# A change to a kernel

A Trainium2 kernel in Tile for eight cores. Each change is traced through the code before it is run; then its result is given, and at the end why.

## The inputs

From the reference program:

~~~python
D_MODEL = 1024
BATCH = 1
SEQ = 512
DEPTH = 1
N_HEADS_A = 8
HEAD_DIM_A = 64
N_IDX_HEADS = 16
IDX_DIM = 64
TOPK_MAX = 256
N_HEADS_B = 8
QK_NOPE_DIM = 64
QK_ROPE_DIM = 32
V_DIM_B = 64
Q_LORA = 384
KV_LORA = 256
D_MIX = N_HEADS_A * HEAD_DIM_A + N_HEADS_B * V_DIM_B
D_FF = 2816
ROPE_THETA = 10000.0
EPS = 1e-6
Q_BLOCK = 128
PROJ_SIZES = (
    N_HEADS_A * HEAD_DIM_A,
    HEAD_DIM_A,
    HEAD_DIM_A,
    N_IDX_HEADS * IDX_DIM,
    IDX_DIM,
    N_IDX_HEADS,
    Q_LORA,
    KV_LORA,
    QK_ROPE_DIM,
)
D_PROJ = sum(PROJ_SIZES)
kernel_name = "hybrid_dsa_mla_macaron"
_drawn_inputs = setup_float32
def setup_float32(seed: int = 0) -> dict:
    key = jax.random.key(0)
    ks = jax.random.split(key, 20)
    def w(k, shape, fan_in):
        return jax.random.normal(k, shape, jnp.float32) * (fan_in ** -0.5)
    def gain(k, shape):
        return 1.0 + 0.1 * jax.random.normal(k, shape, jnp.float32)
    L = DEPTH
    return {
        "x": jax.random.normal(ks[0], (BATCH, SEQ, D_MODEL), jnp.float32),
        "g_ffn1": gain(ks[1], (L, D_MODEL)),
        "w1_gate": w(ks[2], (L, D_MODEL, D_FF), D_MODEL),
        "w1_up": w(ks[3], (L, D_MODEL, D_FF), D_MODEL),
        "w1_down": w(ks[4], (L, D_FF, D_MODEL), D_FF),
        "g_mix": gain(ks[5], (L, D_MODEL)),
        "w_in": w(ks[6], (L, D_MODEL, D_PROJ), D_MODEL),
        "g_q_lat": gain(ks[7], (L, Q_LORA)),
        "g_kv_lat": gain(ks[8], (L, KV_LORA)),
        "w_uq": w(ks[9], (L, Q_LORA, N_HEADS_B * (QK_NOPE_DIM + QK_ROPE_DIM)), Q_LORA),
        "w_ukv": w(ks[10], (L, KV_LORA, N_HEADS_B * (QK_NOPE_DIM + V_DIM_B)), KV_LORA),
        "w_out": w(ks[11], (L, D_MIX, D_MODEL), D_MIX),
        "g_ffn2": gain(ks[12], (L, D_MODEL)),
        "w2_gate": w(ks[13], (L, D_MODEL, D_FF), D_MODEL),
        "w2_up": w(ks[14], (L, D_MODEL, D_FF), D_MODEL),
        "w2_down": w(ks[15], (L, D_FF, D_MODEL), D_FF),
        "g_final": gain(ks[16], (D_MODEL,)),
    }
def setup_float32(seed=0):
    import zlib
    import numpy as np
    out = dict(_drawn_inputs(seed))
    spreads = {}
    factors = {'g_q_lat': 5.571, 'g_kv_lat': 3.918, 'g_ffn2': 3.705}
    for name, (base, spread) in spreads.items():
        noise = np.random.default_rng([zlib.crc32(name.encode()), seed]).standard_normal(out[name].shape)
        drawn = base * np.exp(spread * noise) if base else spread * noise
        out[name] = __import__('jax').numpy.asarray(drawn.astype(out[name].dtype))
    for name, factor in factors.items():
        out[name] = (out[name] * factor).astype(out[name].dtype)
    return out
def setup_inputs():
    return {k: jnp.asarray(v).astype(jnp.bfloat16) for k, v in setup_float32(0).items()}
~~~

## The kernel

This version passes the check below. Parts that the changes do not touch are left out, as marked.

~~~python
import numpy as np
import concourse.bass as bass
from concourse import mybir
from concourse.replica_groups import get_hbm_peer
F32 = mybir.dt.float32
F16 = mybir.dt.float16
BF16 = mybir.dt.bfloat16
ALU = mybir.AluOpType
ACTF = mybir.ActivationFunctionType
AX = mybir.AxisListType
NEG = -1.0e30
EPS = 1e-6
ALLC = ("core_a", "core_b", "hbm")
def input_shard_spec():
    return {
        "w1_gate": (None, None, ALLC),
        "w1_up": (None, None, ALLC),
        "w1_down": (None, ALLC, None),
        "w_uq": (None, None, ALLC),
        "w_ukv": (None, None, ALLC),
    }
def _np_bf16():
    import ml_dtypes
    return ml_dtypes.bfloat16
def _rope_np(dim):
    pos = np.arange(512, dtype=np.float32)
    inv = (10000.0 ** (-np.arange(0, dim, 2, dtype=np.float32) / dim)).astype(np.float32)
    ang = pos[:, None] * inv[None, :]
    return np.cos(ang), np.sin(ang)
def _tables():
    c64, s64 = _rope_np(64)
    c32, s32 = _rope_np(32)
# ... lines 33 to 45 left out
def kernel(tc, ins, outs):
    nc = tc.nc
    PE, DVE, ACT, POOL, SP = nc.tensor, nc.vector, nc.scalar, nc.gpsimd, nc.sync
    GR = [list(range(8))]
# ... lines 50 to 59 left out
    with ExitStack() as es:
# ... lines 61 to 67 left out
        KB = S0 + 25088
        def bt(shape, dt, off, name, bufs=1):
            return big.tile(shape, dt, name=name, offset=off, bufs=bufs)
        WO = S0 + 8704
        XD = D0 + 45056
# ... lines 73 to 89 left out
        recv = bt([128, 4, 1024], BF16, U0 + 35840, "recv")
        def rsqrt(dst, src, p0=0, p1=128):
            n = src.free_size()
            return POOL.tensor_tensor(dst, src, mhalf[p0:p1, 0:n], ALU.pow)
        loads = []
        def dep(a, b, sync=True):
            kind = mybir.DependencyClass.Sync if sync else mybir.DependencyClass.NoSync
            tc.add_manual_dep(a.ins, b.ins.name, mybir.DependencyInfo(kind, mybir.DependencyReason.DATA), reason="order")
        queue = []
        def ld(out, in_, depth=4, after=None, small=False):
            ins_ = SP.dma_start(out=out, in_=in_)
            if after is not None:
                dep(ins_, after)
            if queue:
                dep(ins_, queue[-1], False)
            queue.append(ins_)
            if not small:
                if len(loads) >= depth:
                    dep(ins_, loads[-depth])
                loads.append(ins_)
            return ins_
        def P(shape=(128, 512), dt=F32, tag="mm", bufs=5, name="pm"):
            return ps.tile(list(shape), dt, tag=tag, bufs=bufs, name=name)
        c16t = sb.tile([128, 256], F16, name="c16t")
        cbt = sb.tile([128, 384], BF16, name="cbt")
        ext = sb.tile([128, 8, 8, 16], BF16, name="ext")
        extf = ext[:].rearrange("p i h a -> p (i h a)")
        p2t = sb.tile([128, 128], F32, name="p2t")
        tab = sb.tile([128, 115], F16, name="tab")
        mask = sb.tile([128, 384], BF16, name="mask")
        g1r = sb.tile([8, 128], BF16, name="g1r")
        gfin = sb.tile([128, 512], BF16, name="gfin")
        gq = sb.tile([64, 384], BF16, name="gq")
        gkv = sb.tile([128, 256], BF16, name="gkv")
        w_first = []
        def warm(n, after=None, wz=extf, sync=True, d_=None, tag="sc"):
            if d_ is None:
                d_ = ps.tile([128, 512], F32, tag=tag, bufs={"sc": 1, "tp": 2, "mm": 5}[tag], name="dummy")
            m_ = None
            for i_ in range(n):
                m_ = PE.matmul(d_[:], lhsT=wz[:, 0:128], rhs=wz[:, 0:512], start=True, stop=True)
                if i_ == 0:
                    w_first.append(m_)
                if after is not None and i_ == 0:
                    dep(m_, after, sync)
            return m_
        mhalf = sb.tile([128, 4], F32, name="mhalf")
# ... lines 137 to 149 left out
        ld(g1r[:], ins["g_ffn1"][0].rearrange("(k p) -> k p", p=128), small=True)
        def ld_w1(w, nm):
            for q in range(2):
                ld(w[:, 4 * q:4 * q + 4, :], ins[nm][0].rearrange("(k p) f -> p k f", p=128)[:, 4 * q:4 * q + 4, :], depth=99)
# ... lines 154 to 161 left out
        gr16 = sb.tile([16, 128], BF16, name="gr16")
# ... lines 163 to 169 left out
        ]
        gsrc = gsrc[0] if len(gsrc.shape) == 2 else gsrc
        bcast = [(gq[:], ins["g_q_lat"][0].partition_broadcast(64)), (gkv[64:128, :], ins["g_kv_lat"][0].partition_broadcast(64))]
        bcast += [(gfin[64 * h:64 * h + 64, :], gsrc[512 * h:512 * h + 512].partition_broadcast(64)) for h in range(2)]
# ... lines 174 to 180 left out
        dn_v = ins["w2_down"][0].rearrange("(j p) d -> p j d", p=128)
        def gu_pieces(i, t, c):
            if c == 2:
                return [(t[:, 4 * q:4 * q + 4, :], gu_v[i][:, 4 * q:4 * q + 4, bass.ds(odd * 1408 + 896, 512)]) for q in range(2)]
            return [(t[:, h, 4 * q:4 * q + 4, :], gu_v[i][:, 4 * q:4 * q + 4, 1408 * h + 448 * c:1408 * h + 448 * c + 448])
                    for h in range(2) for q in range(2)]
        gate = sum([gu_pieces(0, w2g[c], c) for c in range(3)], [])
        def ld_gate(n, after=None):
            for _ in range(n):
                ld(*gate.pop(0), after=after)
                after = None
        g1T = sb.tile([128, 8], F32, name="g1T")
        g1rb = sb.tile([8, 128], F16, name="g1rb")
# ... lines 194 to 197 left out
        junk = sb.tile([128, 1024], BF16, name="junk")
        junk2 = bt([128, 1024], BF16, WO + 2048, "junk2")
        warm(8, None, zero)
        dgs = []
        warm_z = zero
# ... lines 203 to 205 left out
        def prep(b):
            ms = sb.tile([128, 1], F32, name="ms", bufs=4)
            rs1 = sb.tile([128, 1], F32, name="rs1", bufs=4)
            msb = sb.tile([128, 1], F32, name="msb", bufs=4)
            sq_ = ACT.activation(junk[:, 0:512], xt[:, b, 0:512], ACTF.Square, scale=1.0 / 32.0, accum_out=ms[:])
            ttr_ = DVE.tensor_tensor_reduce(junk2[:, 0:512], xt[:, b, 512:1024], xt[:, b, 512:1024], 1.0 / 1024.0, EPS, ALU.mult, ALU.add, msb[:])
            if b > 1:
                dep(ttr_, evs[1][0], False)
                dep(sq_, evs[1][1], False)
            ttrs.append(ttr_)
            msa.append(DVE.tensor_tensor(ms[:], ms[:], msb[:], ALU.add))
            pows.append(rsqrt(rs1[:], ms[:]))
            dgx = bt([128, 128], F16, WO + 4096, "dgx", bufs=4)
            dgs.append(DVE.tensor_scalar(dgx[:], identF, rs1[:], None, ALU.mult))
            for q in range(2):
                tpx = P((128, 4, 128), name="tpx")
                for k in range(4):
                    mt_ = PE.matmul(tpx[:, k, :], lhsT=xt[:, b, 512 * q + 128 * k:512 * q + 128 * k + 128], rhs=dgx[:], start=True, stop=True)
                if q == 0:
                    e0 = DVE.tensor_tensor(hT[:, 0:4, 128 * b:128 * b + 128], tpx[:],
                                      g1T[:, 0:4].unsqueeze(2).to_broadcast([128, 4, 128]), ALU.mult)
                else:
                    for k in range(4):
                        e1 = ACT.activation(hT[:, 4 + k, 128 * b:128 * b + 128], tpx[:, k, :], ACTF.Copy, scale=g1T[:, 4 + k:5 + k])
            evs.append((e0, e1))
            if b < 2:
                warm(1 + 2 * b, mt_, zero, False)
        prep(0)
        prep(1)
        for h in range(2):
            POOL.tensor_tensor(pair16[:, 64 * h:64 * h + 64], identF[:, 0:64], identF[:, 64:128], ALU.add)
        p2_i = POOL.tensor_copy(p2t[:], pair16)
        dep(ttrs[1], msa[0], False)
# ... lines 239 to 242 left out
        pgs = {}
        def gu_mm(half, ft, wi_):
            m = fsz[ft]
            if wi_ == 0:
                pgs[ft] = P(name="pg")
            pg = pgs[ft]
            w, o = ((w1g, 0), (w1u, 256))[wi_]
            for k in range(8):
                PE.matmul(pg[0:m, o:o + 256], lhsT=w[:, k, 128 * ft:128 * ft + m],
                          rhs=hT[:, k, 256 * half:256 * half + 256], start=(k == 0), stop=(k == 7))
        def gu_act(half, ft):
            m = fsz[ft]
            pg = pgs[ft]
            sil = bt([128, 256], F32, WO, "sil", bufs=2)
            i_ = ACT.activation(sil[0:m, :], pg[0:m, 0:256], ACTF.Silu)
            DVE.tensor_tensor(act1[0:m, ft, 256 * half:256 * half + 256], sil[0:m, :], pg[0:m, 256:512], ALU.mult)
            return i_
        def gu(half, ft):
            gu_mm(half, ft, 0)
            gu_mm(half, ft, 1)
            return gu_act(half, ft)
        def send(b, o):
            incs.append((cc.sems[len(incs)], b, o, cc.remote_dma_broadcast_einops(
                recv[:, b, o], ysb[:, b, o], remote_sem=cc.sems[len(incs)], rearrange="R (S a) c -> S (R a) c", sizes={"S": 8})))
        def down(b):
            for dh in range(2):
                pd = P(name="pd")
                for ft in range(3):
                    m = fsz[ft]
                    mm_ = PE.matmul(pd[:], lhsT=act1[0:m, ft, 128 * b:128 * b + 128],
                              rhs=w1d[0:m, ft, 512 * dh:512 * dh + 512], start=(ft == 0), stop=(ft == 2))
                if dh == 0:
                    ACT.copy(ysb[:, b, 0:512], pd[:])
                elif b < 3:
                    ev_ = DVE.tensor_copy(ysb[:, b, 512:1024], pd[:])
                else:
                    ev_ = ACT.copy(ysb[:, b, 512:1024], pd[:])
                if b == 3:
                    send(b, slice(512 * dh, 512 * dh + 512))
            if b < 3:
                send(b, slice(0, 1024))
# ... lines 284 to 289 left out
        q16 = sb.tile([128, 16], BF16, name="q16")
        for i in range(8):
            (POOL.tensor_copy if i == 0 else lambda o, x: POOL.tensor_tensor(o, o, x, ALU.add))(q16[:], identF[:, 16 * i:16 * i + 16])
        POOL.memset(cbt[:, 128:384], 0.0)
        srb = sb.tile([128, 4, 64], BF16, name="srb")
        POOL.memset(srb[:], 0.0)
        for b in range(4):
            POOL.tensor_scalar(cbt[:, 128 + 80 * b:144 + 80 * b], q16[:], 0.5, None, ALU.mult)
            POOL.tensor_copy(srb[:, b, 16 * b:16 * b + 16], tab[:, 98:114])
        POOL.tensor_copy(ext[:], identB.rearrange("p (i a) -> p i a", a=16).unsqueeze(2).to_broadcast([128, 8, 8, 16]))
# ... lines 300 to 315 left out
        gr16f = sb.tile([16, 128], F16, name="gr16f")
# ... lines 317 to 319 left out
        gT16 = sb.tile([128, 16], F32, name="gT16")
        ACT.copy(gT16[:], g16p[:])
        for b in range(4):
            for dh in range(2):
                m_ = PE.matmul(pr[64 * dh:64 * dh + 64, :], lhsT=srb[:, b, :], rhs=xt[:, b, 512 * dh:512 * dh + 512], start=(b == 0), stop=False,
                               skip_group_check=True)
                dep(m_, last_mm, False)
        tcol = sb.tile([128, 2], F32, name="tcol")
        DVE.tensor_copy(tcol[:, 0:1], tab[:, 97:98])
        DVE.tensor_copy(tcol[:, 1:2], tab[:, 114:115])
        ones = sb.tile([1, 128], F16, name="ones")
        POOL.memset(ones[:], 1.0)
        pm = P((128, 256), tag="tp", bufs=2, name="pm")
        dep(PE.matmul(pm[:], lhsT=ones[:], rhs=krow[:], start=True, stop=True), m_, False)
        DVE.tensor_scalar(mask[:, 128:384], pm[:], tcol[:, 0:1], NEG, ALU.is_gt, ALU.mult)
        DVE.tensor_scalar(mask[:, 0:128], pm[:, 0:128], tcol[:, 1:2], -NEG, ALU.is_gt, ALU.mult)
        for b in range(4):
            for dh in range(2):
                pr_l = PE.matmul(pr[64 * dh:64 * dh + 64, :], lhsT=cbt[:, 128 + 64 * b:192 + 64 * b],
                          rhs=recv[:, b, 512 * dh:512 * dh + 512], start=False, stop=(b == 3), skip_group_check=True)
        x1 = sb.tile([128, 512], F32, name="x1")
        ld_gate(2)
        for q in range(2):
            ld(wqa[:, 4 * q:4 * q + 4, :], win[:, 4 * q:4 * q + 4, 0:512], after=last_down if q == 0 else None)
        wuq0 = bt([128, 288], BF16, S0 + 2048, "wuq0")
        ld(wuq0[:], ins["w_uq"][0].rearrange("(p k) f -> p (k f)", p=128), small=True)
        ld(wukv[:], ins["w_ukv"][0].rearrange("(p k) f -> p k f", p=128), small=True)
        ld(allrope[64:128, :], rope_d[:, :], small=True)
        for b_ in bcast:
            ld(*b_, small=True)
        t_, v_ = gate.pop(0)
        gate[0:0] = [(t_[:, 2 * i:2 * i + 2, :], v_[:, 2 * i:2 * i + 2, :]) for i in range(2)]
        ld_gate(1)
        def stats(src, k, nm, pre=1.0):
            s_ = sb.tile([128, 3], F32, name=nm + "s")
            POOL.memset(s_[:, 2:3], 0.5 * EPS / (k * k))
            for i in range(2):
                o = slice(256 * i, 256 * i + 256)
                ACT.activation(junk[:, o], src[:, o], ACTF.Square, scale=pre / (32.0 * k), accum_out=s_[:, i:i + 1])
            pp = P((128, 3), F32, tag="tp", bufs=2, name=nm + "p")
            PE.matmul(pp[:], lhsT=p2t[:], rhs=s_[:], start=True, stop=True)
            r_ = sb.tile([128, 1], F32, name=nm + "r")
            DVE.tensor_reduce(r_[:], pp[:], axis=AX.X, op=ALU.add)
            rsqrt(r_[:], r_[:])
            return r_
        tr_last = []
        def transpose4(src, g0, dt, nm, n_warm=0, wtag="sc"):
            dsts = []
            gv = gT16[:, g0:g0 + 8].rearrange("p (h j) -> p j h", h=2)
            for i in range(2):
                tp_ = P((128, 2, 128), dt, name=nm + "tp")
                for j in range(2):
                    t_ = PE.transpose(tp_[:, j, :], src[:, 256 * i + 128 * j:256 * i + 128 * j + 128], identF if dt == F16 else identB)
                if n_warm and i == 1:
                    warm(n_warm, t_, sync=False, tag=wtag)
                dst = sb.tile([128, 2, 128], dt, name=nm + str(i))
                DVE.tensor_tensor(dst[:].rearrange("p j (h t) -> p j h t", h=2), tp_[:].rearrange("p j (h t) -> p j h t", h=2),
                                  gv[:, 2 * i:2 * i + 2, :].unsqueeze(3).to_broadcast([128, 2, 2, 64]), ALU.mult)
                dsts.append(dst)
            tr_last[:] = [t_]
            return dsts
        HS = 64.0
        hm = sb.tile([128, 512], F16, name="hm")
        for i in range(2):
            DVE.tensor_scalar(hm[:, 256 * i:256 * i + 256], pr[:, 256 * i:256 * i + 256], 1.0 / HS, None, ALU.mult)
        hmT = transpose4(hm, 0, F16, "hmT", 2)
        rm = stats(hm, HS, "nm", HS)
        ACT.copy(x1[:], pr[:])
        def hk(hT_, k):
            return hT_[(k % 4) // 2][:, k % 2, 64 * (k // 4):64 * (k // 4) + 64]
        pki = P((128, 64), name="pki")
        for k in range(8):
            PE.matmul(pki[0:64, 0:16], lhsT=hk(hmT, k), rhs=wb[:, k, 64:80], start=(k == 0), stop=(k == 7))
            PE.matmul(pki[64:128, :], lhsT=hk(hmT, k), rhs=wb[:, k, 0:64], start=(k == 0), stop=(k == 7))
        C64, S64, C32, S32 = tab[:, 0:32], tab[:, 32:64], tab[:, 64:80], tab[:, 80:96]
        rope_first, rope_tb, rope_kv = [], [], []
        def rope(eng, dst, src, p0, p1, nh, hd, C, S, nm, dt=F16, off=None):
            n = p1 - p0
            if off is None:
                ta = sb.tile([128, nh, 2, hd], dt, name=nm + "a")
                tb = sb.tile([128, nh, 2, hd], dt, name=nm + "b")
            else:
                ta = bt([128, nh, 2, hd], dt, off, nm + "a")
                tb = bt([128, nh, 2, hd], dt, off + 1024, nm + "b")
            sv = src.rearrange("p h (t d) -> p h t d", t=2)
            Cb = C[p0:p1, :].unsqueeze(1).unsqueeze(1).to_broadcast([n, nh, 2, hd])
            Sb = S[p0:p1, :].unsqueeze(1).to_broadcast([n, nh, hd])
            rope_first.append(eng.tensor_tensor(ta[p0:p1], sv, Cb, ALU.mult))
            tbs = [eng.tensor_tensor(tb[p0:p1, :, i, :], sv[:, :, 1 - i, :], Sb, ALU.mult) for i in range(2)]
            if nm == "rka":
                rope_tb.extend(tbs)
                rope_tb.append(rope_first[-1])
            dv = dst.rearrange("p h (t d) -> p h t d", t=2)
            eng.tensor_tensor(dv[:, :, 0, :], ta[p0:p1, :, 0, :], tb[p0:p1, :, 0, :], ALU.subtract)
            last = eng.tensor_tensor(dv[:, :, 1, :], ta[p0:p1, :, 1, :], tb[p0:p1, :, 1, :], ALU.add)
            if nm == "rka":
                rope_kv.append(last)
            return last
        pqis, pqi_m = [], []
        for q in range(2):
            pqi = P((128, 256), name="pqi")
            pqis.append(pqi)
            for k in range(8):
                for h in range(2):
                    pqi_m.append(PE.matmul(pqi[64 * h:64 * h + 64, :], lhsT=hk(hmT, k), rhs=wqi[:, k, 512 * h + 256 * q:512 * h + 256 * q + 256],
                                           start=(k == 0), stop=(k == 7)))
        wi16 = sb.tile([64, 16], F16, name="wi16")
        ks = sb.tile([128, 5, 128], F16, name="ks")
        ksb = sb.tile([128, 224], F16, name="ksb")
        kss = sb.tile([128, 2], F32, name="kss")
        krr = sb.tile([128, 32], F16, name="krr")
        mine = sb.tile([128, 8, 64], F16, name="mine")
        kvall = bt([128, 8, 8, 64], F16, U0 + 22528, "kvall")
        idk = c16t[64:128, 64:128]
        qiT = sb.tile([128, 4, 128], F16, name="qiT")
        with tc.collective(replica_groups=GR, shared_outs=[kvall[:]], sems=4) as cc:
            with tc.high_priority():
                DVE.tensor_scalar(ksb[64:128, 160:224], pki[64:128, :], rm[64:128, :], None, ALU.mult)
                rki_l = rope(DVE, ks[64:128, 0:1, 0:64], ksb[64:128, 160:224].unsqueeze(1), 64, 128, 1, 32, C64, S64, "rki")
                wi_c = DVE.tensor_scalar(wi16[:], pki[0:64, 0:16], rm[0:64, :], None, ALU.mult)
                dep(wi_c, rki_l, False)
                tk = P((128, 64), F16, tag="tp", bufs=2, name="tk")
# ... lines 442 to 449 left out
                wcol = sb.tile([128, 8], F16, name="wcol")
                DVE.tensor_copy(wcol[0:64, :], pw[0:64, 0:8])
                DVE.tensor_copy(wcol[64:128, :], pw[64:128, 8:16])
                wsel = sb.tile([128, 8, 64], F16, name="wsel")
                wsel_i = POOL.tensor_tensor(wsel[:], pair16[:, 0:64].unsqueeze(1).to_broadcast([128, 8, 64]), wcol[:].unsqueeze(2).to_broadcast([128, 8, 64]), ALU.mult)
                pkq_mm = []
                pkq = P(tag="tp", bufs=2, name="pkq")
# ... lines 457 to 461 left out
                kq = sb.tile([128, 384], F32, name="kq")
                kq_i = ACT.activation(kq[:], pkq[:, 0:384], ACTF.Copy, scale=rm[:, 0:1])
                tqi = P((128, 4, 128), F16, tag="tp", bufs=2, name="tqi")
                for q in range(2):
# ... lines 466 to 478 left out
                    ACT.copy(qiT[:, 2 * q:2 * q + 2, :], tqi[:, 2 * q:2 * q + 2, :])
                ksb_i = DVE.tensor_scalar(ksb[64:128, 0:160], pkq[64:128, 256:416], rm[64:128, :], None, ALU.mult)
                rope(DVE, ks[64:128, 1:2, 0:64], ksb[64:128, 32:96].unsqueeze(1), 64, 128, 1, 32, C64, S64, "rka")
                rk_i = rope_first[-1]
                sqk_i = ACT.activation(junk[64:128, 0:256], kq[64:128, 0:256], ACTF.Square, scale=1.0 / 16.0, accum_out=kss[64:128, 0:1])
                kkg = sb.tile([128, 256], F32, name="kkg")
                kkg_i = POOL.tensor_tensor(kkg[64:128, :], kq[64:128, 0:256], gkv[64:128, :], ALU.mult)
                dep(POOL.tensor_scalar(kss[64:128, 0:1], kss[64:128, 0:1], EPS, None, ALU.add), kkg_i, False)
                kss_i = rsqrt(kss[64:128, 1:2], kss[64:128, 0:1], 64, 128)
                kqg = sb.tile([64, 384], F32, name="kqg")
                kqg_i = POOL.tensor_tensor(kqg[:], kq[0:64, :], gq[:], ALU.mult)
                css = sb.tile([64, 2], F32, name="css")
                css_i = ACT.activation(junk[0:64, 0:384], kq[0:64, :], ACTF.Square, scale=float(384.0 ** -0.5), accum_out=css[:, 0:1])
                csa_i = POOL.tensor_scalar(css[:, 1:2], css[:, 0:1], EPS, None, ALU.add)
                rsqrt(css[:, 1:2], css[:, 1:2], 0, 64)
                rkr_l = rope(POOL, krr[64:128, :].unsqueeze(1), ksb[64:128, 0:32].unsqueeze(1), 64, 128, 1, 16, C32, S32, "rkr")
# ... lines 495 to 505 left out
                cqn = sb.tile([64, 384], F16, name="cqn")
# ... lines 507 to 517 left out
            cc.wait_inc(cc.sems[3], inc3, acquire=[kvall[:, 4:7]])
        def keys(p0, p1, j):
            return kvall[p0:p1, j, :, :].rearrange("p r (b a) -> p b r a", b=4)
        w2u = [bt([128, 2, 8, 448], BF16, U0, "w2u0"), bt([128, 2, 8, 448], BF16, U0 + 22528, "w2u1"), bt([128, 8, 512], BF16, U0 + 14336, "w2u2")]
        w2d = [bt([128, 7, 1024], BF16, D0 + h * 14336, f"w2d{h}") for h in range(2)] + [bt([128, 4, 1024], BF16, D0 + 28672, "w2d2")]
        ld_gate(5, pw_i)
        for q in range(4):
            ld(wout[:, 2 * q:2 * q + 2, :], ins["w_out"][0].rearrange("(k p) f -> p k f", p=128)[:, 2 * q:2 * q + 2, :],
               after=mine_c if q == 1 else None)
        ld_gate(3)
        up0 = gu_pieces(1, w2u[0], 0)
# ... lines 529 to 532 left out
        POOL.tensor_copy(kan[:].rearrange("p (b r a) -> p b r a", b=4, r=8), kvall[:, 1, :, :].rearrange("p r (b a) -> p b r a", b=4))
        psc = P((128, 256), tag="sc", bufs=1, name="psc")
        psc0 = PE.matmul(psc[:], lhsT=identB, rhs=mask[:, 128:384], start=True, stop=False, skip_group_check=True)
        pi_mm = []
        rls, psc_mm = [], []
        def idx_score(c):
            j, par = c // 2, c % 2
            pi = P(name="pi")
            pi_mm.append(PE.matmul(pi[:], lhsT=qiT[64 * par:64 * par + 64, j, :],
                      rhs=kvall[64 * par:64 * par + 64, 0, :, :].rearrange("p r (b a) -> p b r a", b=4), start=True, stop=True))
            return pi
        pis = [idx_score(c) for c in range(4)]
        for t_ in tk2_l:
            dep(t_, pi_mm[3], False)
        for c in range(8):
            rl = bt([128, 512], BF16, A0 + 9216, "rl", bufs=4)
            if c % 2 == 0:
                rls.append(ACT.activation(rl[:], pis[c][:], ACTF.Relu))
            else:
                rls.append(DVE.tensor_scalar(rl[:], pis[c][:], 0.0, None, ALU.max))
            for h in range(2):
# ... lines 554 to 599 left out
        qT = sb.tile([128, 512], F16, name="qT")
        qn_i = ACT.activation(qT[:], pq[:], ACTF.Copy, scale=-(96.0 ** -0.5))
        for o in (slice(256, 512), slice(0, 256)):
            POOL.tensor_tensor(qT[64:128, o], qT[64:128, o], allrope[64:128, o], ALU.mult)
        POOL.tensor_copy(kT[64:128, :].rearrange("p (b r a) -> p b r a", b=4, r=8), keys(64, 128, 7))
        tv = P((128, 4, 64), F16, tag="tp", bufs=2, name="tv")
# ... lines 606 to 608 left out
        rq8 = sb.tile([128, 1], F32, name="rq8")
        POOL.tensor_scalar(rq8[:], rm[:], -0.125, None, ALU.mult)
        qas = sb.tile([128, 4, 64], F16, name="qas")
        qas_i = ACT.activation(qas[:].rearrange("p h d -> p (h d)"), pqa[:, 0:256], ACTF.Copy, scale=rq8[:, 0:1])
        dep(qas_i, qn_i, False)
        qar = sb.tile([128, 256], F16, name="qar")
# ... lines 615 to 619 left out
        thr = sb.tile([128, 1], F32, name="thr")
        POOL.memset(m_s[:, 0:1], -NEG)
        POOL.memset(m_r[:, 129:130], NEG * 0.5)
        with tc.high_priority():
# ... lines 624 to 631 left out
            for h in range(2):
                DVE.tensor_tensor(m_r[64 * h:64 * h + 64, 0:129], m_s[64 * h:64 * h + 64, 0:129], m_s[64 * (1 - h):64 * (1 - h) + 64, 128::-1], ALU.min)
            DVE.reduce_max(thr[:], m_r[:, 0:130], axis=AX.X)
            DVE.tensor_scalar(selm[:], psc[:], thr[:], -NEG, ALU.is_lt, ALU.mult)
        for o_ in rope_kv:
            dep(tk_i[0], o_, False)
        mixT = sb.tile([128, 8, 64], F16, name="mixT")
# ... lines 639 to 642 left out
        van = sb.tile([128, 4, 64], F16, name="van")
# ... lines 644 to 647 left out
        qaT = sb.tile([64, 4, 128], F16, name="qaT")
# ... lines 649 to 659 left out
        for jj, b in enumerate((3, 2, 1, 0)):
            n = 128 * (b + 1)
            st = sb.tile([128, 3], F32, name="mlast", bufs=4)
            red_ = DVE.tensor_reduce(st[:, 0:1], S_m[b][:, 0:n], axis=AX.X, op=ALU.min)
            order = (mr_i[8], tk_i[9], mr_i[9], tk_i[10], mr_i[10])
            dep(red_, order[jj], False)
            dep(order[jj + 1], red_, False)
            pe_ = bt([128, 512], F16, XD + 4096 if jj < 2 else A0 + 14336, "pexp", bufs=2)
            exps.append(ACT.activation(pe_[:, 0:n], S_m[b][:, 0:n], ACTF.Exp, bias=st[:, 0:1], scale=-1.0, accum_out=st[:, 1:2]))
            POOL.tensor_tensor(st[:, 2:3], st[:, 1:2], mhalf[:, 1:2], ALU.pow)
            dg = bt([128, 128], F16, XD + 6144, "diag", bufs=4)
            diags.append(ACT.activation(dg[:], identF, ACTF.Copy, scale=st[:, 2:3]))
            tp_ = P((128, 4, 128), tag="mm" if b > 1 else "tp", bufs=5 if b > 1 else 2, name="tpp")
            for kt in range(b + 1):
                PE.matmul(tp_[:, kt, :], lhsT=pe_[:, 128 * kt:128 * kt + 128], rhs=dg[:], start=True, stop=True)
            pts[b] = sb.tile([128, 4, 128], F16, name="ptr", bufs=4)
            ptrs.append(ACT.copy(pts[b][:, 0:b + 1, :], tp_[:, 0:b + 1, :]))
        dep(ptrs[0], exps[3], False)
        dep(qaT_0, diags[3], False)
# ... lines 679 to 703 left out
        pod = podf[:, 0:256].rearrange("p (m b a) -> p m b a", m=4, b=4)
        pxh = [P((128, 256), tag="tp", bufs=2, name="px0")]
        def px_part(k, after=None, cs=(0, 1)):
            for i in cs:
              for dh in range(2):
                o = 512 * dh + 256 * i
                m_ = PE.matmul(pxh[i][64 * dh:64 * dh + 64, :], lhsT=mixT[:, k, :], rhs=wout[:, k, o:o + 256], start=(k == 7), stop=(k == 3),
                               skip_group_check=True)
                if after is not None:
                    dep(m_, after, False)
            return m_
        for b in (3, 2, 1, 0):
            n = 128 * (b + 1)
            n0 = min(n, 256)
            S_ = S_d[b]
            mk_i = PE.matmul(S_[:, 0:n0], lhsT=extf[:, 128 * b:128 * b + 128], rhs=selm[:, 0:n0], start=False, stop=(n <= 256),
                      skip_group_check=True)
            if n > 256:
                mk_i = PE.matmul(S_[:, 256:n], lhsT=extf[:, 512 + 128 * b:640 + 128 * b], rhs=selm[:, 0:n - 256], start=False, stop=True,
                          skip_group_check=True)
        warm(2, mk_i, sync=False)
        pxh.append(P((128, 256), tag="sc", bufs=1, name="px1"))
        px_l = px_part(7, mk_i)
        exd, cpd, ptds = [], [], {}
        for b in (3, 2, 1, 0):
            n = 128 * (b + 1)
            S_ = S_d[b]
            st = sb.tile([128, 3], F32, name="dst", bufs=4)
            DVE.tensor_reduce(st[:, 0:1], S_[:, 0:n], axis=AX.X, op=ALU.min)
            pe_ = bt([128, 512], F16, XD, "pexd", bufs=4)
            exd.append(ACT.activation(pe_[:, 0:n], S_[:, 0:n], ACTF.Exp, bias=st[:, 0:1], scale=-1.0, accum_out=st[:, 1:2]))
            DVE.reciprocal(st[:, 2:3], st[:, 1:2])
            dg = bt([128, 128], F16, XD + 6144, "diag", bufs=4)
            dgd = DVE.tensor_scalar(dg[:], identF, st[:, 2:3], None, ALU.mult)
            tp_ = P((128, 4, 128), name="tpd")
            for kt in range(b + 1):
                tpd_i = PE.matmul(tp_[:, kt, :], lhsT=pe_[:, 128 * kt:128 * kt + 128], rhs=dg[:], start=True, stop=True)
                if kt == 0 and b in (3, 1):
                    dep(tpd_i, px_l, False)
            if b == 2:
                px_l = px_part(6, tpd_i)
            pt = bt([128, 4, 128], F16, A0 + 17440, "ptd", bufs=4)
            if b in (0, 2):
                cpd.append(DVE.tensor_copy(pt[:, 0:b + 1, :], tp_[:, 0:b + 1, :]))
            else:
                cpd.append(ACT.copy(pt[:, 0:b + 1, :], tp_[:, 0:b + 1, :]))
            ptds[b] = pt
        for b in (3, 2, 1, 0):
            for kt in range(b + 1):
                for par in range(2):
                    pod_i = PE.matmul(pod[64 * par:64 * par + 64, :, b, :], lhsT=van[:, kt, :],
                              rhs=ptds[b][:, kt, :].rearrange("p (m t a) -> p t m a", m=4, t=2)[:, par], start=(kt == 0), stop=(kt == b))
        px_part(5, tpd_i)
        px_part(4, pod_i)
        dep(cpd[0], exd[3], False)
        dep(cpd[1], dgd, False)
        last_exp = ACT.copy(mixT[:, 0:4, :], pod[:].rearrange("p m b a -> p m (b a)"))
        dep(ACT.preload_act_table(ACTF.Silu), last_exp, False)
        for i in range(2):
            for k in range(4):
                px_last = px_part(k, cs=(i,))
        x2 = x1
        x2b = sb.tile([128, 512], BF16, name="x2b")
        warm(2, px_last, sync=False, tag="mm")
        for i in range(2):
            DVE.tensor_tensor(x2b[:, 256 * i:256 * i + 256], pxh[i][:], x1[:, 256 * i:256 * i + 256], ALU.add)
        R0 = G0 + 36864
        h2P = [bt([128, 2, 128], BF16, R0 + 512 * i, f"h2P{i}") for i in range(2)]
        yrecv = bt([128, 512], BF16, R0 + 1024, "yrecv")
        yx = bt([128, 512], BF16, R0 + 2048, "yx")
        r2T = bt([128, 1], F32, R0 + 3072, "r2T")
        h2T = transpose4(x2b, 8, BF16, "h2T", 2, "mm")
        for i in range(2):
            DVE.tensor_tensor(x2[:, 256 * i:256 * i + 256], pxh[i][:], x1[:, 256 * i:256 * i + 256], ALU.add)
        r2 = stats(x2, 1.0, "n2")
        for pc in gu_pieces(1, w2u[1], 1):
            ld(*pc)
        for q in range(2):
            ld(w2d[2][:, 2 * q:2 * q + 2, :], dn_v[:, bass.ds(odd * 11 + 7 + 2 * q, 2), :])
        for j0 in range(0, 7, 2):
            j1 = min(j0 + 2, 7)
            for h in range(2):
                ld(w2d[h][:, j0:j1, :], dn_v[:, 11 * h + j0:11 * h + j1, :])
        a2 = bt([128, 1408], BF16, XD, "a2")
        a2T = bt([128, 11, 128], BF16, XD + 2816, "a2T")
        pgu_mm, tpa_first, py_mm, px_mm = [], [], [], []
        py = P(tag="sc", bufs=1, name="py")
        def to_pair(cc, sem, *pairs):
            for arm in tc.SwitchCoreId([mybir.EngineType.Pool], n=128):
                peer = get_hbm_peer(arm.pa)
                for dst, src in pairs:
                    cc.remote_dma(dst, src, remote_sem=sem, pid=peer.peer_pid, routing_id=peer.peer_routing_id, dma_engine_mask=peer.peer_dma_mask)
        with tc.collective(replica_groups=GR, shared_outs=[h2P[0][:], h2P[1][:], r2T[:], yrecv[:]], sems=3) as cc:
            passed_i = cc.remote_sem_update_broadcast(cc.sems[2])
            passed = passed_i.ins
            dep(passed_i, po_c, False)
            to_pair(cc, cc.sems[0], (h2P[0][:], h2T[0][:]), (h2P[1][:], h2T[1][:]), (r2T[64:128, :], r2[64:128, :]))
            DVE.tensor_copy(r2T[0:64, :], r2[0:64, :])
            cc.wait_inc(cc.sems[0], 48, acquire=[h2P[0][:], h2P[1][:], r2T[64:128, :]])
            jdone = 0
            for c, (n, o) in enumerate(((448, 0), (448, 448), (512, 896))):
                pgu = []
                for w in (w2g[c], w2u[c]):
                    pp = P((128, n), name="pgu")
                    for k in range(8):
                        for h in range(2):
                            lhs, rhs = (hk(h2T, k), w[:, h, k, :]) if c < 2 else (hk((h2T, h2P)[h], k), w[:, k, :])
                            pgu_mm.append(PE.matmul(pp[64 * h:64 * h + 64, :], lhsT=lhs, rhs=rhs, start=(k == 0), stop=(k == 7)))
                    pgu.append(pp)
                rr = r2 if c < 2 else r2T
                sil = bt([128, 512], F32, XD + 5632, "sil2", bufs=2)
                ACT.activation(sil[:, 0:n], pgu[0][:], ACTF.Silu, scale=rr[:, 0:1])
                DVE.scalar_tensor_tensor(a2[:, o:o + n], pgu[1][:], rr[:], sil[:, 0:n], ALU.mult, ALU.mult)
                jn = (o + n) // 128
                tpa = P((128, 4, 128), BF16, tag="tp", bufs=2, name="tpa")
                for j in range(jdone, jn):
                    t_ = PE.transpose(tpa[:, j - jdone, :], a2[:, 128 * j:128 * j + 128], identB)
                    if j == jdone:
                        tpa_first.append(t_)
                DVE.tensor_copy(a2T[:, jdone:jn, :], tpa[:, 0:jn - jdone, :])
                jdone = jn
            pyx = P(name="pyx")
            for j in range(4):
                for dh in range(2):
                    px_mm.append(PE.matmul(pyx[64 * dh:64 * dh + 64, :], lhsT=a2T[:, 7 + j, 64:128], rhs=w2d[2][:, j, 512 * dh:512 * dh + 512],
                                           start=(j == 0), stop=(j == 3)))
            ACT.copy(yx[:], pyx[:])
            to_pair(cc, cc.sems[1], (yrecv[:], yx[:]))
            jh = [(j, h) for j0 in range(0, 7, 2) for h in range(2) for j in range(j0, min(j0 + 2, 7))]
            jh = jh[0:8] + [(7 + j, 0) for j in range(4)] + jh[8:]
            for i, (j, h) in enumerate(jh):
                for dh in range(2):
                    py_mm.append(PE.matmul(py[64 * dh:64 * dh + 64, :], lhsT=a2T[:, j, 64 * h:64 * h + 64],
                                           rhs=(w2d[h][:, j] if j < 7 else w2d[2][:, j - 7])[:, 512 * dh:512 * dh + 512],
                                           start=(i == 0), stop=(i == len(jh) - 1)))
            for c in range(3):
                dep(tpa_first[c], pgu_mm[32 * c + 43] if c < 2 else py_mm[7], False)
            dep(px_mm[0], py_mm[11], False)
            dep(py_mm[12], px_mm[-1], False)
            cc.wait_inc(cc.sems[1], 16, acquire=[yrecv[:]])
            cc.wait_inc(cc.sems[2], passed.remote_sem_inc(), acquire=[yrecv[:]])
        DVE.scalar_tensor_tensor(x2[:], yrecv[:], 0.5, x2[:], ALU.mult, ALU.add)
        x3 = bt([128, 512], F32, XD + 8448, "x3")
        fin = sb.tile([128, 512], BF16, name="fin")
        xg = bt([128, 256], F32, XD + 8448 - 2048, "xg")
        finall = bt([128, 8, 512], BF16, G0, "finall")
        fo = bt([128, 8, 256], BF16, G0 + 8192, "fo")
        rall = bt([128, 8, 1], F32, G0 + 16384, "rall")
        cols = [slice(256 * p, 256 * p + 256) for p in range(2)]
        with tc.collective(replica_groups=GR, shared_outs=[finall[:], rall[:]], sems=3) as cc:
            def send(dst, src, sem):
                return cc.remote_dma_broadcast_einops(dst, src, remote_sem=sem, repeat="R p f -> S p R f")
            for o in cols:
                DVE.scalar_tensor_tensor(x3[:, o], py[:, o], 0.5, x2[:, o], ALU.mult, ALU.add)
            DVE.tensor_tensor(fin[:, cols[0]], x3[:, cols[0]], gfin[:, cols[0]], ALU.mult)
            DVE.tensor_tensor(xg[:], x3[:, cols[1]], gfin[:, cols[1]], ALU.mult)
            r3 = stats(x3, 1.0, "n3")
            inc0 = send(finall[:, :, cols[0]], fin[:, cols[0]], cc.sems[0])
            incr = send(rall[:], r3[:], cc.sems[1])
            DVE.tensor_scalar(fin[:, cols[1]], xg[:], r3[:], None, ALU.mult)
            inc1 = send(finall[:, :, cols[1]], fin[:, cols[1]], cc.sems[2])
            cc.wait_inc(cc.sems[0], inc0, acquire=[finall[:, :, cols[0]]])
            cc.wait_inc(cc.sems[1], incr, acquire=[rall[:]])
            cc.wait_inc(cc.sems[2], inc1, acquire=[finall[:, :, cols[1]]])
        ov = outs[0][0].rearrange("n (h c) -> h n c", h=2)
        for r in range(8):
            if r in (2, 5):
                ACT.activation(fo[:, r, :], finall[:, r, cols[0]], ACTF.Copy, scale=rall[:, r, :])
            elif r == 7:
                POOL.tensor_scalar(fo[:, r, :], finall[:, r, cols[0]], rall[:, r, :], None, ALU.mult)
            else:
                DVE.tensor_scalar(fo[:, r, :], finall[:, r, cols[0]], rall[:, r, :], None, ALU.mult)
        o_ = SP.dma_start(out=ov[:, :, cols[0]], in_=fo[:])
        ACT.dma_start(out=ov[:, :, cols[1]], in_=finall[:, :, cols[1]])
~~~

## The check

Each version is built for the chip and then run in the instruction-level simulator with its race detector on. The run must end, and the outputs must be finite and agree with the reference within bounds. A version can fail by a data race, a semaphore race, a deadlock, NaN or inf, wrong values, a read of memory that it has not written, or a refusal by the build. The simulator fills memory that was never written with NaN and refuses most reads of bytes that still belong to an earlier tile. Tile gives a tile its slot at its first write; tiles of one tag take their slots in the order in which the code first writes them, while other ready work may be reordered; a deadlock over slots is found when the kernel is built. The race detector takes semaphore waits and drains, with what follows from them, as order. Queue order serves between TensorE's matmuls and transposes, except in the row-tile case below; on another engine it does not order a compute instruction's write after an earlier compute instruction's read, whatever the distance. It also counts as data races, when nothing orders them, two engines on one PSUM bank and 32-partition quadrant, reads included; two matmuls from different row tiles of one tiling mode into one bank and quadrant; and two Pool instructions in which different Q7 cores both read or both write the same 16 partitions, the cores being counted from each operand's start partition. A wait on an engine's compute instruction covers its earlier compute instructions. Most reads of SBUF or PSUM bytes last written under another tensor's name are refused, padding included.

## Change 1, to the kernel above

~~~diff
--- before.py
+++ after.py
@@ -373,10 +373,10 @@
                 if n_warm and i == 1:
                     warm(n_warm, t_, sync=False, tag=wtag)
                 dst = sb.tile([128, 2, 128], dt, name=nm + str(i))
-                DVE.tensor_tensor(dst[:].rearrange("p j (h t) -> p j h t", h=2), tp_[:].rearrange("p j (h t) -> p j h t", h=2),
+                tr_dve = DVE.tensor_tensor(dst[:].rearrange("p j (h t) -> p j h t", h=2), tp_[:].rearrange("p j (h t) -> p j h t", h=2),
                                   gv[:, 2 * i:2 * i + 2, :].unsqueeze(3).to_broadcast([128, 2, 2, 64]), ALU.mult)
                 dsts.append(dst)
-            tr_last[:] = [t_]
+            tr_last[:] = [t_, tr_dve]
             return dsts
         HS = 64.0
         hm = sb.tile([128, 512], F16, name="hm")
@@ -764,7 +764,7 @@
                 px_last = px_part(k, cs=(i,))
         x2 = x1
         x2b = sb.tile([128, 512], BF16, name="x2b")
-        warm(2, px_last, sync=False, tag="mm")
+        warm(1, px_last, sync=False, tag="mm")
         for i in range(2):
             DVE.tensor_tensor(x2b[:, 256 * i:256 * i + 256], pxh[i][:], x1[:, 256 * i:256 * i + 256], ALU.add)
         R0 = G0 + 36864
@@ -774,7 +774,9 @@
         r2T = bt([128, 1], F32, R0 + 3072, "r2T")
         h2T = transpose4(x2b, 8, BF16, "h2T", 2, "mm")
         for i in range(2):
-            DVE.tensor_tensor(x2[:, 256 * i:256 * i + 256], pxh[i][:], x1[:, 256 * i:256 * i + 256], ALU.add)
+            x2_i = DVE.tensor_tensor(x2[:, 256 * i:256 * i + 256], pxh[i][:], x1[:, 256 * i:256 * i + 256], ALU.add)
+            if i == 0:
+                dep(x2_i, tr_last[1], False)
         r2 = stats(x2, 1.0, "n2")
         for pc in gu_pieces(1, w2u[1], 1):
             ld(*pc)
@@ -787,7 +789,7 @@
         a2 = bt([128, 1408], BF16, XD, "a2")
         a2T = bt([128, 11, 128], BF16, XD + 2816, "a2T")
         pgu_mm, tpa_first, py_mm, px_mm = [], [], [], []
-        py = P(tag="sc", bufs=1, name="py")
+        pyh = [P((128, 256), tag="sc", bufs=1, name="py0")]
         def to_pair(cc, sem, *pairs):
             for arm in tc.SwitchCoreId([mybir.EngineType.Pool], n=128):
                 peer = get_hbm_peer(arm.pa)
@@ -831,15 +833,19 @@
             to_pair(cc, cc.sems[1], (yrecv[:], yx[:]))
             jh = [(j, h) for j0 in range(0, 7, 2) for h in range(2) for j in range(j0, min(j0 + 2, 7))]
             jh = jh[0:8] + [(7 + j, 0) for j in range(4)] + jh[8:]
-            for i, (j, h) in enumerate(jh):
+            pyh.append(P((128, 256), name="py1"))
+            steps = [(i, c) for i in range(15) for c in range(2)] + [(i, c) for c in range(2) for i in range(15, 18)]
+            for i, c in steps:
+                j, h = jh[i]
                 for dh in range(2):
-                    py_mm.append(PE.matmul(py[64 * dh:64 * dh + 64, :], lhsT=a2T[:, j, 64 * h:64 * h + 64],
-                                           rhs=(w2d[h][:, j] if j < 7 else w2d[2][:, j - 7])[:, 512 * dh:512 * dh + 512],
-                                           start=(i == 0), stop=(i == len(jh) - 1)))
+                    o = 512 * dh + 256 * c
+                    py_mm.append(PE.matmul(pyh[c][64 * dh:64 * dh + 64, :], lhsT=a2T[:, j, 64 * h:64 * h + 64],
+                                           rhs=(w2d[h][:, j] if j < 7 else w2d[2][:, j - 7])[:, o:o + 256],
+                                           start=(i == 0), stop=(i == 17)))
             for c in range(3):
-                dep(tpa_first[c], pgu_mm[32 * c + 43] if c < 2 else py_mm[7], False)
-            dep(px_mm[0], py_mm[11], False)
-            dep(py_mm[12], px_mm[-1], False)
+                dep(tpa_first[c], pgu_mm[32 * c + 43] if c < 2 else py_mm[15], False)
+            dep(px_mm[0], py_mm[23], False)
+            dep(py_mm[24], px_mm[-1], False)
             cc.wait_inc(cc.sems[1], 16, acquire=[yrecv[:]])
             cc.wait_inc(cc.sems[2], passed.remote_sem_inc(), acquire=[yrecv[:]])
         DVE.scalar_tensor_tensor(x2[:], yrecv[:], 0.5, x2[:], ALU.mult, ALU.add)
@@ -853,8 +859,8 @@
         with tc.collective(replica_groups=GR, shared_outs=[finall[:], rall[:]], sems=3) as cc:
             def send(dst, src, sem):
                 return cc.remote_dma_broadcast_einops(dst, src, remote_sem=sem, repeat="R p f -> S p R f")
-            for o in cols:
-                DVE.scalar_tensor_tensor(x3[:, o], py[:, o], 0.5, x2[:, o], ALU.mult, ALU.add)
+            for c, o in enumerate(cols):
+                DVE.scalar_tensor_tensor(x3[:, o], pyh[c][:], 0.5, x2[:, o], ALU.mult, ALU.add)
             DVE.tensor_tensor(fin[:, cols[0]], x3[:, cols[0]], gfin[:, cols[0]], ALU.mult)
             DVE.tensor_tensor(xg[:], x3[:, cols[1]], gfin[:, cols[1]], ALU.mult)
             r3 = stats(x3, 1.0, "n3")
~~~

### Trace

1. Hunks in order.
 - `transpose4` now names its DVE result `tr_dve` and stores `[t_, tr_dve]` in `tr_last`.
 - The warm-up after `px_last` drops from 2 matmuls to 1, still on tag "mm".
 - `x2_i` at i == 0 gains a NoSync edge on `tr_last[1]`.
 - `py`, one [128, 512] tile of tag "sc", becomes `pyh[0]` = py0, [128, 256], tag "sc".
 - `pyh.append(P((128, 256), name="py1"))` adds py1 with the default tag "mm" (5 slots). The down matmul loop is cut into `steps`, each 256 columns wide. The indices in four `dep` calls are rescaled: 7→15, 11→23, 12→24, and `px_mm[-1]` stays.
 - The x3 loop reads `pyh[c][:]` in place of `py[:, o]`.

2. `tr_last`. Each `transpose4` call refills the list, so after the h2T call `tr_last[1]` is the multiply that writes h2T1. Does the edge `dep(x2_i, tr_last[1], False)` loop back? That multiply needs the transposes, which need both x2b additions, which read `pxh[i]` and x1. x2 is x1, so the in-place write at i == 0 already follows the x2b read of those columns. Nothing on the h2T path reads x2. The edge points backwards in code order and joins two DVE instructions; since nothing on the h2T path waits for the x2 addition at i == 0, no cycle arises here. Any use of `tr_last` in the left-out lines cannot be seen.

3. `warm(1, px_last, sync=False, tag="mm")`. One dummy tile, one matmul with start and stop set, no reader. `m_` is still assigned. The dummy is first written after `px_last`, in code order, as before. This closes at once.

4. Loop counts. `jh` has 14 pairs from the 0..6 range plus four `(7 + j, 0)`, so 18, and `stop=(i == 17)` matches the last. `steps` has 15·2 + 2·3 = 36 entries with two `dh` each, so 72 matmuls.
 - i = 0, c = 0 gives py_mm[0], [1] into py0; i = 0, c = 1 gives py_mm[2], [3] into py1.
 - i = 3, c = 1 gives py_mm[14], [15].
 - i = 5, c = 1 gives py_mm[22], [23], into py1.
 - i = 6, c = 0 starts at py_mm[24].
 - The tail is (15,0), (16,0), (17,0), (15,1), (16,1), (17,1), so both accumulators see i = 0..17 once.
 The rescaled indices name the same step boundaries as 7, 11 and 12 did with two matmuls per i.

5. Operands and accumulation. Right-hand columns are `o = 512 * dh + 256 * c`, at most 768..1023, within 1024. Output partitions are 64·dh..64·dh+63, so each half has its own two quadrants. The Trainium skill's PSUM page says that the first matmul's flag clears the bank only in the quadrants written, so dh = 1 with start set does not spoil dh = 0. py0 and py1 are different tiles of different tags, hence different banks. K is 128 for all of them, so there is no row tiling. Column meaning: x3 columns 256c..256c+255 on half dh take model columns 512·dh + 256·c onward, as the old `py[:, o]` did. The values are as before.

6. Slot of py0. Tag "sc" has one slot, previously held by px1, whose last readers are the x2 additions. The old py had the same tag and the same predecessor, and 256 fp32 columns fit in the bank. The x3 read at c = 0 takes the whole of py0, which matmuls have written in full.

7. Slot of py1: does the "mm" order agree with the manual edges? First writes in tag "mm", in code order, near the end: the six `pgu` tiles, then pyx, whose first write is px_mm[0] (`for j in range(4)` at j = 0, dh = 0), then py1, whose first write is py_mm[2]. The `pyh.append` line also stands after pyx's matmuls. Tiles of one tag are first written in the order the code writes them, so px_mm[0] has to come before py_mm[2].

8. The edges against that order. `dep(a, b)` calls `add_manual_dep(a.ins, b.ins.name)`, and `ld` uses `dep(ins_, after)`, so a follows b. `dep(px_mm[0], py_mm[23], False)` therefore puts px_mm[0] after py_mm[23]. py_mm[23] accumulates into `pyh[1][64:128, :]` at i = 5; it follows py_mm[3], which started that half of the same tile, and py1 gets its slot only at its first write, py_mm[2].
 - py1's first write waits for pyx's first write, by tag order.
 - pyx's first write, px_mm[0], waits for py_mm[23], by the edge.
 - py_mm[23] waits for py1 to have been given its slot and started.
 That is a ring with no way out. A free slot among the five does not help, since it is the order within the tag that blocks, not the number of slots.

9. Did the earlier version hold the same ring? There `py` was of tag "sc" while pyx was of "mm". py_mm[0..11] could be written before px_mm[0] because their tags have separate orders. The move of half the accumulator into "mm" is what joins the two orders.

10. A second ring by another edge: `dep(tpa_first[2], py_mm[15], False)`. px_mm[0] reads `a2T[:, 7, 64:128]`, which is copied from the third `tpa`, whose first transpose follows py_mm[15]. py_mm[15] is i = 3, c = 1, again in py1, which again stands behind pyx. So even without the edge on py_mm[23] the same waiting would occur. `tpa` itself has tag "tp" and takes no part in the "mm" order.

11. Remaining places. `dep(py_mm[24], px_mm[-1], False)` only puts later py matmuls behind pyx and is consistent with code order. x3 at c = 1 reads py1 [128, 256] with one PSUM input and x2 from SBUF, legal for the Vector engine. `stats(x3, ...)` draws from "tp", not "mm", so py1's lifetime does not block it. `cc` waits and increments are unchanged: 48, 16 and `passed.remote_sem_inc()`.

12. Weighing. Values, bank clearing, operand rules and semaphores show no fault. The only fault found is the ring between pyx and py1: first-write order in tag "mm" wants px_mm[0] before py_mm[2], while two printed edges want py_mm matmuls of py1 before px_mm[0]. It does not depend on the schedule, and a slot deadlock is found while the kernel is built, before any simulated value. The forecast is a deadlock.

Verdict before the run: it deadlocks (chance of passing: 5 in 100).

### Result

The version deadlocked.

~~~text
concourse.bass_interp.DeadlockException: Deadlock detected!
Core 0, ins I-1702, InstMatmult from kernel.py::822 deadlocked waiting for instruction I-1862, InstMatmult from kernel.py::842 to start in instruction I-1702
Core 0, ins I-1703, InstMatmult from kernel.py::822 deadlocked waiting for instruction I-1702, InstMatmult from kernel.py::822 to start in instruction I-1703
Core 0, ins I-1704, InstMatmult from kernel.py::822 deadlocked waiting for instruction I-1703, InstMatmult from kernel.py::822 to start in instruction I-1704
Core 0, ins I-1706, InstTensorCopy from kernel.py::825 deadlocked waiting for instruction I-1704, InstMatmult from kernel.py::822 to complete in instruction I-1706
Core 0, ins I-1706, InstTensorCopy from kernel.py::825 deadlocked waiting for instruction I-1703, InstMatmult from kernel.py::822 to complete in instruction I-1706
Core 0, ins I-1706, InstTensorCopy from kernel.py::825 deadlocked waiting for instruction I-1705, InstMatmult from /
~~~

## Trying a fix

Step 10 found this ring: the third `tpa` transpose, I-1702 at line 822, waits for py matmul I-1862 at line 842. Step 8 names its companion edge. A repair must write py1 before pyx in code order; no PSUM bank is spare for a separate tag.

~~~diff
--- before.py
+++ after.py
@@ -825,11 +825,4 @@
                 DVE.tensor_copy(a2T[:, jdone:jn, :], tpa[:, 0:jn - jdone, :])
                 jdone = jn
-            pyx = P(name="pyx")
-            for j in range(4):
-                for dh in range(2):
-                    px_mm.append(PE.matmul(pyx[64 * dh:64 * dh + 64, :], lhsT=a2T[:, 7 + j, 64:128], rhs=w2d[2][:, j, 512 * dh:512 * dh + 512],
-                                           start=(j == 0), stop=(j == 3)))
-            ACT.copy(yx[:], pyx[:])
-            to_pair(cc, cc.sems[1], (yrecv[:], yx[:]))
             jh = [(j, h) for j0 in range(0, 7, 2) for h in range(2) for j in range(j0, min(j0 + 2, 7))]
             jh = jh[0:8] + [(7 + j, 0) for j in range(4)] + jh[8:]
@@ -837,4 +830,12 @@
             steps = [(i, c) for i in range(15) for c in range(2)] + [(i, c) for c in range(2) for i in range(15, 18)]
             for i, c in steps:
+                if (i, c) == (6, 0):
+                    pyx = P(name="pyx")
+                    for j in range(4):
+                        for dh in range(2):
+                            px_mm.append(PE.matmul(pyx[64 * dh:64 * dh + 64, :], lhsT=a2T[:, 7 + j, 64:128], rhs=w2d[2][:, j, 512 * dh:512 * dh + 512],
+                                                   start=(j == 0), stop=(j == 3)))
+                    ACT.copy(yx[:], pyx[:])
+                    to_pair(cc, cc.sems[1], (yrecv[:], yx[:]))
                 j, h = jh[i]
                 for dh in range(2):
~~~

The block now stands after py_mm[23] and before py_mm[24], so py1 is first written before pyx and the "mm" order agrees with every printed edge. Tag "mm" then holds at most py1, pyx and the last two `pgu` tiles in its five slots. The remaining risk is a second fault behind the deadlock, or the Switch of `to_pair` standing between the py matmuls; the edges already crossed it before, so passing is likely. Chance of passing: 86 in 100.

The patched version passed the check.

The run confirms that the new order of first writes ends the deadlock; it does not try the hunks one by one, and the patched version was not run on a chip. The patch cures the fault and gives up nothing of the change. "must write py1 before pyx" is too strong: a `pyx` under another tag would also leave the "mm" order. "at most py1, pyx and the last two `pgu` tiles" is not shown: earlier `pgu` tiles may be unread at py_mm[2].

## Why change 1 failed

The check's rule decides it: tiles of one tag are first written in the order in which the code writes them, however many slots are free. A manual edge that asks for the reverse, directly or through reads of other tiles, closes a ring. In the starting kernel the one `py` had tag "sc" and `pyx` had "mm", so the "mm" order never touched the accumulator.

On a chip. The build stops while the instructions are being ordered, so no program exists and nothing reaches a chip.

The trace in hindsight. Steps 7 and 8 decided it, with step 10 naming the very edge that the message prints first. The result agrees with step 8, where the order within the tag blocks and not the number of slots; the printed part of the message says nothing of slots.

Step 1 is false in "The indices in four `dep` calls are rescaled": three indices are rescaled, 7→15, 11→23 and 12→24. By data, step 2 goes too far in that the transposes behind `tr_last[1]` need both x2b additions: the multiply that writes h2T1 reads only the transposes of x2b columns 256 to 511, so only the second addition's result; the edge still makes no cycle. Step 6 is false in giving px1 both x2 additions as its last readers: only the addition at i == 1 reads it, and the slot of py0 is free after that one. Step 4's counts hold: 18 pairs, 36 steps and 72 matmuls, and py_mm[15] and py_mm[23] both fall on c = 1.

The trace named no second fault beyond the two rings, and neither ring is in the patched version. Step 2 left open any use of `tr_last` in left-out lines; the failure does not turn on it.

To carry over. When an accumulator is split and one half moves to another pool tag, list the first writes of that tag in code order and compare them with every manual edge that puts one of the new tile's matmuls ahead of a tile written earlier under that tag, following reads through other tiles as well.
